# A change to a kernel

A Trainium2 kernel in raw Bass. Each change is traced through the code before it is run; then its result is given, and at the end why.

## The inputs

From the reference program:

~~~python
D_MODEL = 1024
BATCH = 1
SEQ = 1024
DEPTH = 1
DEC_BATCH = 8
DEC_SEQ = 1
PAST_LEN = 8192
PAGE_SIZE = 128
HEAD_DIM = 64
D_MIX = D_MODEL
SSD_HEADS = 8
SSD_D = SSD_HEADS * HEAD_DIM
SSD_GROUPS = 2
SSD_HEADS_PER_GROUP = SSD_HEADS // SSD_GROUPS
SSD_STATE = 128
SSD_CONV = 4
SSD_CONV_CH = SSD_D + 2 * SSD_GROUPS * SSD_STATE
SSD_CHUNK = 128
NSA_HEADS = 8
NSA_KV_HEADS = 2
NSA_GQA = NSA_HEADS // NSA_KV_HEADS
NSA_D = NSA_HEADS * HEAD_DIM
KV_D = NSA_KV_HEADS * HEAD_DIM
CMP_BLOCK = 64
CMP_HIDDEN = 128
SEL_BLOCK = 64
TOP_N = 16
WINDOW = 512
Q_BLOCK = 128
ROT_DIM = HEAD_DIM // 4
ROPE_THETA = 500000.0
N_EXPERTS = 64
TOP_K = 6
N_EXPERT_GROUPS = 8
TOPK_GROUPS = 4
D_EXPERT = 256
D_SHARED = 256
ROUTED_SCALE = 2.5
MOE_BLOCK = 128
DEEPNORM_ALPHA = (2.0 * DEPTH) ** 0.25
DEEPNORM_BETA = (8.0 * DEPTH) ** -0.25
LN_EPS = 1e-5
RMS_EPS = 1e-5
NEG = -1e30
FORCED_SCORE = 1e4
D_IN = sum(IN_SIZES)
kernel_name = 'hymba_ssd_nsa_moe_deepnorm_step'
~~~

The reference program's inputs, by name, type and shape:

~~~text
x_prompt: float32 [1, 1024, 1024]
x_sample: float32 [8, 1, 1024]
cache_kv_cmp: float32 [1, 640, 128, 2, 2, 64]
cache_kv_sel: float32 [1, 640, 128, 2, 2, 64]
page_table: int32 [8, 64]
cache_kv_win: float32 [1, 8, 512, 2, 2, 64]
state_ssm: float32 [1, 8, 8, 64, 128]
state_conv: float32 [1, 8, 3, 1024]
emb_ln_g: float32 [1024]
emb_ln_b: float32 [1024]
w_in: float32 [1, 1024, 2848]
conv_w: float32 [1, 4, 1024]
conv_b: float32 [1, 1024]
dt_bias: float32 [1, 8]
a_log: float32 [1, 8]
d_skip: float32 [1, 8]
ssd_norm_w: float32 [1, 512]
cmp_pe: float32 [1, 2, 64, 64]
cmp_w1: float32 [1, 2, 64, 64, 128]
cmp_b1: float32 [1, 2, 128]
cmp_w2: float32 [1, 2, 128, 64]
cmp_b2: float32 [1, 2, 64]
w_out: float32 [1, 1024, 1024]
ln1_g: float32 [1, 1024]
ln1_b: float32 [1, 1024]
router_w: float32 [1, 1024, 64]
router_bias: float32 [1, 64]
exp_w_gate: float32 [1, 64, 1024, 256]
exp_w_up: float32 [1, 64, 1024, 256]
exp_w_down: float32 [1, 64, 256, 1024]
sh_w_gate: float32 [1, 1024, 256]
sh_w_up: float32 [1, 1024, 256]
sh_w_down: float32 [1, 256, 1024]
ln2_g: float32 [1, 1024]
ln2_b: float32 [1, 1024]
~~~

## The kernel

This version passes the check below. Parts that the changes do not touch are left out, as marked.

~~~python
from contextlib import ExitStack
import numpy as np
import concourse.bass as bass
from concourse import mybir
F32 = mybir.dt.float32
I32 = mybir.dt.int32
U32 = mybir.dt.uint32
ALU = mybir.AluOpType
ACT = mybir.ActivationFunctionType
AX = mybir.AxisListType
P = 128
D = 1024
DC = D // P
SEQ = 1024
NT = SEQ // P
NS = 8
# ... lines 17 to 26 left out
ALPHA = 2.0 ** 0.25
# ... lines 28 to 39 left out
    def sb(name, shape, dt=F32):
        t = ctx.enter_context(nc.sbuf_tensor(name, shape, dt))
        return t
    k.ident = sb("ident", [P, P])
    k.mask_le = sb("mask_le", [P, P])
    k.ones = sb("ones", [P, P])
# ... lines 46 to 49 left out
        def sb(name, shape, dt=F32):
            return ctx.enter_context(nc.sbuf_tensor(name, shape, dt))
        def ps(name, shape):
            return ctx.enter_context(nc.psum_tensor(name, shape, F32))
        def sem(name):
            k.sems.append(ctx.enter_context(nc.semaphore(name)))
            return k.sems[-1]
        w = sb("w_in_sb", [P, DC, D_IN])
        room = k.room
        gain, bias, xin, xn = (room[:, i * D:(i + 1) * D] for i in range(4))
        hT = room[:, 4 * D:5 * D].rearrange("p (c r) -> p c r", r=P)
# ... lines 61 to 64 left out
        stats, mv, rstd = sb("stats", [P, 2, 6]), sb("mv", [P, 2]), sb("rstd", [P, 2])
# ... lines 66 to 68 left out
        pT = ps("pT", [P, 2, 512])
# ... lines 70 to 72 left out
        consts, x_loaded, x_taken = sem("consts"), sem("x_loaded"), sem("x_taken")
        stats_ready, rstd_ready, xn_ready, xn_stored = sem("stats_ready"), sem("rstd_ready"), sem("xn_ready"), sem("xn_stored")
        hT_in_psum, hT_ready = sem("hT_in_psum"), sem("hT_ready")
# ... lines 76 to 296 left out
    def sb(name, shape, dt=F32):
        return ctx.enter_context(nc.sbuf_tensor(name, shape, dt))
# ... lines 299 to 303 left out
    def sb(name, shape, dt=F32):
        return ctx.enter_context(nc.sbuf_tensor(name, shape, dt))
    k.xbcT, k.xbcS = sb("xbcT", [P, DC, 3 + SEQ]), sb("xbcS", [P, DC, NS])
    k.cw, k.cb = sb("conv_w_sb", [P, DC, 4]), sb("conv_b_sb", [P, DC])
def alloc_room(nc, ctx, k):
# ... lines 309 to 311 left out
    k.w_out = room.rearrange("p (c n) -> p c n", c=DC)
    k.w1_loaded, k.w_out_loaded = (ctx.enter_context(nc.semaphore(n)) for n in ("w1_loaded", "w_out_loaded"))
def ssd(nc, k, d):
    with ExitStack() as ctx:
        def sb(name, shape, dt=F32):
            return ctx.enter_context(nc.sbuf_tensor(name, shape, dt))
        def ps(name, shape):
            return ctx.enter_context(nc.psum_tensor(name, shape, F32))
        def sem(name):
            k.sems.append(ctx.enter_context(nc.semaphore(name)))
            return k.sems[-1]
# ... lines 323 to 347 left out
        pR = ps("ssd_pR", [P, 2, 512])
        consts, z_loaded, silu_done = sem("ssd_consts"), sem("z_loaded"), sem("silu_done")
        conv_done, sp_v, sp_a, pr_ready, sums_done = sem("conv_done"), sem("sp_v"), sem("sp_a"), sem("pr_ready"), sem("sums_done")
        staged, in_psum, d_ready, exp_ready, m_ready = sem("staged"), sem("chunk_in_psum"), sem("d_ready"), sem("exp_ready"), sem("m_ready")
        yoff_done, ydiag_done, state_done, h_ready, xd_ready = (sem(n) for n in ("yoff_done", "ydiag_done", "state_done", "h_ready", "xd_ready"))
# ... lines 353 to 417 left out
        def _(v):
# ... lines 419 to 486 left out
            def norm(R, n):
                v.wait_ge(rms_ready, n + 1)
                for gr in range(2):
                    cols = slice(gr * 256, gr * 256 + 256)
                    nc.vector.scalar_tensor_tensor(out=y2[0:R, cols], in0=y2[0:R, cols], scalar=ms[0:R, 2 + gr:3 + gr],
                                                   in1=normw[0:R, cols], op0=ALU.mult, op1=ALU.mult)
                v.drain().then_inc(y_ready, 1)
# ... lines 494 to 675 left out
def compress(nc, k, d):
    with ExitStack() as ctx:
        def sb(name, shape, dt=F32):
            return ctx.enter_context(nc.sbuf_tensor(name, shape, dt))
        def ps(name, shape):
            return ctx.enter_context(nc.psum_tensor(name, shape, F32))
        def sem(name):
            k.sems.append(ctx.enter_context(nc.semaphore(name)))
            return k.sems[-1]
# ... lines 685 to 693 left out
        consts = sem("cmp_consts")
# ... lines 695 to 730 left out
        def _(sp):
# ... lines 732 to 739 left out
            def step(b, h, x, n, last):
                sp.wait_ge(pages_used[x], n + 1)
                load_pages(sp, b, h, x, SP_PAGES, pages_loaded)
            groups(sp, step)
        @block.gpsimd
        def _(g):
            g.wait_ge(pt_loaded, 16)
            def step(b, h, x, n, last):
                g.wait_ge(pages_used[x], n + 1)
                load_pages(g, b, h, x, POOL_PAGES, pool_pages_loaded)
# ... lines 750 to 757 left out
        def _(pe):
# ... lines 759 to 781 left out
            def step(b, h, x, n, last):
                pe.wait_ge(pages_loaded[x], n * direct + direct + (PROMPT_DMAS if x == PX else 0))
                pe.wait_ge(pool_pages_loaded[x], n * pool + pool)
                pe.wait_ge(hid_ready[h], b + 1)
                layer1(x, h, lambda c, kv: cached[x][:, c, kv], 4 * GP)
                if h == 0 and not (isinstance(b, int) and b == 0):
                    layer2(b - 1)
# ... lines 789 to 791 left out
        def _(act):
# ... lines 793 to 795 left out
            def silu(h, npages):
                for kv in range(2):
                    src = ph[h][:, kv * P:kv * P + 4 * npages].rearrange("f (gb h) -> f h gb", h=2)
                    nc.scalar.activation(hid[h][:, kv, :, 0:2 * npages], src, ACT.Silu, bias=b1p[:, kv:kv + 1])
                act.drain().then_inc(hid_ready[h], 1)
# ... lines 801 to 808 left out
            def step(b, h, x, n, last):
                act.wait_ge(pages_used[x], n + 2)
                act.wait_ge(kv_in_psum, b + 1)
                silu(h, GP)
                with (act.If(last) if last is not None else ExitStack()):
                    load_pages(act, b + 1 + h, 1 - h, x, ACT_PAGES, pages_loaded)
# ... lines 815 to 836 left out
def attend(nc, k, d):
    with ExitStack() as ctx:
        def sb(name, shape, dt=F32):
            return ctx.enter_context(nc.sbuf_tensor(name, shape, dt))
        def ps(name, shape):
            return ctx.enter_context(nc.psum_tensor(name, shape, F32))
        def sem(name):
            k.sems.append(ctx.enter_context(nc.semaphore(name)))
            return k.sems[-1]
        V = [sb(f"v_rows{br}", [P, NT, P]) for br in range(2)]
        K = [k.kselT, k.kwinT]
        WK = (WIN_T + 1) * P
# ... lines 849 to 861 left out
        pT = ps("att_pT", [P, 2, 512])
        pO = [ps(f"att_pO{gr}", [P, 512]) for gr in range(2)]
        consts = sem("att_consts")
# ... lines 865 to 920 left out
        def _(pe):
# ... lines 922 to 937 left out
            def turn(s, gr):
                n = keys(pairs[s][0], pairs[s][2])
                pe.wait_ge(exped[gr], s + 1)
                before = s if gr else s - 1
                if before >= 0:
                    pe.wait_ge(copied_a[1 - gr], before + 1)
                    if wide_until(before):
                        pe.wait_ge(copied_b[1 - gr], wide_until(before))
                for i in range(n // P):
                    mm = nc.tensor.transpose(pT[:, i // 4, (i % 4) * P:(i % 4 + 1) * P], Sm[s % 2][gr][:, i * P:(i + 1) * P],
                                             k.ident[:])
                mm.then_inc(turned_[gr], 1)
# ... lines 950 to 989 left out
        def _(v):
# ... lines 991 to 1006 left out
            def mask_and_max(s, gr):
# ... lines 1008 to 1010 left out
                mask = mask_win[:, 0:WK] if br and n == WK else mask_sel[:, SEQ - n:SEQ]
# ... lines 1012 to 1035 left out
            hs = Pc[:].rearrange("p t (h j) -> p t h j", j=16)
# ... lines 1037 to 1107 left out
QR = 32
PIECES = [None, (0, 0), (0, 1), (1, 0), (1, 1)]
def sample(nc, k, d):
    with ExitStack() as ctx:
        def sb(name, shape, dt=F32):
            return ctx.enter_context(nc.sbuf_tensor(name, shape, dt))
        def ps(name, shape):
            return ctx.enter_context(nc.psum_tensor(name, shape, F32))
        def sem(name):
            k.sems.append(ctx.enter_context(nc.semaphore(name)))
            return k.sems[-1]
# ... lines 1119 to 1127 left out
        half, idxf, idx = sb("half", [P, 2]), sb("idxf", [P, 2, 2]), sb("idx", [P, 4], U32)
# ... lines 1129 to 1140 left out
        pA, pB, pC, pD = (ps(f"smp_p{c}", [P, 512]) for c in "ABCD")
        pWin, pSel, pL, pM = (ps(n, [P, 512]) for n in ("pv_window", "pv_selected", "sums", "maxima"))
        consts, dve, pe_, act_ = sem("smp_consts"), sem("smp_dve"), sem("smp_pe"), sem("smp_act")
# ... lines 1144 to 1148 left out
        idx_ready, shifted, expd, new_rows, stored, y_ready = (
# ... lines 1150 to 1202 left out
        def _(pe):
# ... lines 1204 to 1218 left out
            nc.tensor.transpose(pC[:, 2 * P:2 * P + 64], sP[:], k.ident[0:64, 0:64]).then_inc(pe_, 1)
# ... lines 1220 to 1233 left out
            for n, sel in enumerate(PIECES):
                hs, u, rows = (2, 0, QR + 1) if sel is None else (1, n % 2, QR)
                pe.wait_ge(local_max, n + 1)
                nc.tensor.transpose(pM[0:4 * hs, 0:P], m[:, 0:hs].rearrange("p h c -> p (h c)"), k.ident[:]).then_inc(max_turned, 1)
                pe.wait_ge(max_joined, n + 1)
                nc.tensor.transpose(pM[:, P:P + 4 * hs], mtx[0:4 * hs].rearrange("p a b -> p (a b)"),
                                    k.ident[0:4 * hs, 0:4 * hs]).then_inc(max_spread, 1)
# ... lines 1241 to 1258 left out
        def _(act):
# ... lines 1260 to 1262 left out
            for n, sel in enumerate(PIECES):
                act.wait_ge(shifted, n + 2)
                hs, rows = (2, QR + 1) if sel is None else (1, QR)
                nc.scalar.activation(S[:, 0:hs, :, 0:rows], S[:, 0:hs, :, 0:rows], ACT.Exp, scale=SCALE).then_inc(expd, 1)
            act.wait_ge(shifted, len(PIECES) + 2)
            nc.scalar.activation(wj[:], wj[:], ACT.Exp, scale=SCALE).then_inc(expd, 1)
        @block.vector
        def _(v):
# ... lines 1271 to 1335 left out
            def piece(n, u, heads, rows):
                hs = len(heads)
# ... lines 1338 to 1406 left out
            for q in range(2):
                for gr in range(2):
                    src = pSel[0:32, (gr * 2 + q) * P + gr * HD:(gr * 2 + q) * P + gr * HD + HD]
# ... lines 1410 to 1425 left out
NE, TOPK, NGRP, KGRP = 64, 6, 8, 4
NBLK = (NTOK * TOPK + NE * (P - 1)) // P + 1
MIN_BLK = NTOK * TOPK // P
FE = 256
def alloc_routing(nc, ctx, k):
    def sb(name, shape, dt=F32):
        return ctx.enter_context(nc.sbuf_tensor(name, shape, dt))
# ... lines 1433 to 1435 left out
def route(nc, k, d):
    with ExitStack() as ctx:
        def sb(name, shape, dt=F32):
            return ctx.enter_context(nc.sbuf_tensor(name, shape, dt))
        def ps(name, shape):
            return ctx.enter_context(nc.psum_tensor(name, shape, F32))
        def sem(name):
            k.sems.append(ctx.enter_context(nc.semaphore(name)))
            return k.sems[-1]
        wr = sb("router_sb", [P, DC, P])
# ... lines 1446 to 1455 stand in the diff
        g8, gs, gt, gi, gif = sb("grp_top", [P, 8, 8]), sb("grp_score", [P, 8]), sb("grp_sorted", [P, 8]), sb("grp_idx", [P, 8], U32), sb("grp_idx_f", [P, 8])
        gk, keep = sb("grp_oh", [P, 8, KGRP]), sb("grp_keep", [P, 8])
        et, ei, ef = sb("exp_top", [P, 8]), sb("exp_idx", [P, 8], U32), sb("exp_choice", [P, NT + 1, TOPK])
        io64, lt, thr = sb("iota64", [P, NE]), sb("mask_lt", [P, P]), sb("block_starts", [P, 16])
        oh, ohw = sb("choice_oh", [P, TOPK, NE]), sb("choice_prod", [P, TOPK, NE])
        ws = sb("w_sum", [P, 2])
        mask, pre, dst = sb("chosen", [P, NT + 1, NE]), sb("tokens_before", [P, NT + 1, NE]), sb("dest_all", [P, NT + 1, NE])
        cmp_, nbl, incl = sb("cnt_cmp", [P, NE, 16]), sb("n_blocks_e", [P, NE]), sb("blocks_incl", [P, NE])
# ... lines 1464 to 1470 left out
        ip, ble, be = sb("iota_p", [P, 1]), sb("blk_cmp", [P, NE]), sb("blk_expert", [P, 1])
        half_counts = sb("half_counts", [1, NE])
        io128 = sb("slot_in_block", [P, P])
# ... lines 1474 to 1516 stand in the diff
                              (sgu[:, :, FE:2 * FE], d["sh_up"].rearrange("(c p) n -> p c n", p=P)),
# ... lines 1518 to 1527 stand in the diff
            g.memset(mhalf[:], -0.5)
            g.drain()
            def inv_std(t, R):
                g.wait_ge(stats_ready, t + 1)
                nc.gpsimd.tensor_tensor(rstd[0:R, 0:1], mv[0:R, 1:2], eps[0:R, :], ALU.add)
                g.drain()
                nc.gpsimd.tensor_tensor(rstd[0:R, 1:2], rstd[0:R, 0:1], mhalf[0:R, :], ALU.pow).then_inc(rstd_ready, 1)
            with g.Fori(0, NT) as t:
                inv_std(t, P)
# ... lines 1537 to 1634 stand in the diff
            v.wait_ge(consts, 16 * 13)
            v.drain()
            nc.vector.tensor_scalar(tokf[:], tokf[:], 1.0, None, ALU.add)
# ... lines 1638 to 1672 stand in the diff
                v.drain()
                nc.vector.reciprocal(sc_[0:R], sc_[0:R])
                v.drain()
                nc.vector.tensor_tensor(bi[0:R], sc_[0:R], rbias[0:R], ALU.add)
# ... lines 1677 to 1708 left out
                nc.vector.tensor_tensor(oh[0:R], i3, e3(ef[0:R, bass.ds(t, 1)].rearrange("p a c -> p c a"), [R, TOPK, NE]),
                                        ALU.is_equal)
                v.drain()
                nc.vector.tensor_reduce(mask[0:R, bass.ds(t, 1)].rearrange("p a e -> p (a e)"),
                                        oh[0:R].rearrange("p c e -> p e c"), AX.X, ALU.add)
                nc.vector.tensor_tensor(ohw[0:R], oh[0:R], e3(sc_[0:R].rearrange("p (a e) -> p a e", a=1), [R, TOPK, NE]), ALU.mult)
                v.drain().then_inc(r_free, 1)
# ... lines 1716 to 1718 left out
                nc.vector.tensor_reduce(ws[0:R, 0:1], wt, AX.X, ALU.add)
                v.drain()
                nc.vector.reciprocal(ws[0:R, 1:2], ws[0:R, 0:1])
# ... lines 1722 to 1749 stand in the diff
                src = pO[:, 0, t * NE:(t + 1) * NE] if t < 8 else pO[:, 1, 0:NE]
                nc.vector.tensor_tensor(pre[:, t + 1], pre[:, t], src, ALU.add)
# ... lines 1752 to 1758 stand in the diff
            nc.vector.tensor_reduce(nbl[:], cmp_[:], AX.X, ALU.add)
            v.drain()
            nc.vector.tensor_tensor_scan(incl[:], k.ones[:, 0:NE], nbl[:], 0.0, ALU.mult, ALU.add)
            v.drain()
            nc.vector.tensor_tensor(nbl[:], incl[:], nbl[:], ALU.subtract)
            nc.vector.tensor_scalar(ble[:], incl[:], ip[:, 0:1], None, ALU.is_le)
            v.drain()
            nc.vector.tensor_reduce(be[:], ble[:], AX.X, ALU.add)
            nc.vector.tensor_scalar(nbl[:], nbl[:], float(P), None, ALU.mult)
            v.drain()
            nc.vector.tensor_scalar(be[:], be[:], float(NE - 1), None, ALU.min)
# ... lines 1770 to 1775 stand in the diff
                v.drain()
                nc.vector.tensor_tensor(oh[:], oh[:], e3(dst[:, t].rearrange("p (a e) -> p a e", a=1), [P, TOPK, NE]), ALU.mult)
# ... lines 1778 to 1783 stand in the diff
            v.drain()
            nc.vector.tensor_scalar(blkf[:], blkf[:], 12582912.0, None, ALU.subtract)
# ... lines 1786 to 1788 left out
            for t, R in enumerate(rows_of):
                if t >= 2:
                    v.wait_ge(placed, t - 1)
                for c in range(TOPK):
                    nc.vector.tensor_scalar(at_slot[t % 2][0:R, c], io128[0:R], slotf[0:R, t, c:c + 1], None, ALU.is_equal)
                    for a, value in enumerate((tokf[0:R, t:t + 1], chosen_w[0:R, t, c:c + 1])):
# ... lines 1795 to 1800 stand in the diff
            nc.vector.tensor_scalar(half_counts[:, 0:NBLK // 2], io64[0:1, 0:NBLK // 2], 2.0, incl[0:1, NE - 1:NE], ALU.mult, ALU.is_lt)
            v.drain()
            nc.vector.tensor_reduce(ws[0:1, 0:1], half_counts[:, 0:NBLK // 2], AX.X, ALU.add)
            v.drain()
            nc.vector.tensor_tensor(ws[0:1, 1:2], incl[0:1, NE - 1:NE], ws[0:1, 0:1], ALU.subtract)
# ... lines 1806 to 1809 left out
            nc.vector.tensor_copy(k.slot_w[:], pG[:, NBLK:2 * NBLK])
            nc.vector.tensor_scalar(vacant[:], pG[:, 0:NBLK], 0.0, None, ALU.is_equal)
            nc.vector.tensor_scalar(ip[:], ip[:], float(NTOK + 1), None, ALU.add)
            v.drain()
# ... lines 1814 to 1819 stand in the diff
        def sb(name, shape, dt=F32):
            return ctx.enter_context(nc.sbuf_tensor(name, shape, dt))
        def ps(name, shape):
            return ctx.enter_context(nc.psum_tensor(name, shape, F32))
        def sem(name):
            k.sems.append(ctx.enter_context(nc.semaphore(name)))
            return k.sems[-1]
        def two(make, name, *a):
            return [make(f"{name}{u}", *a) for u in range(2)]
        wg, wu, wd = two(sb, "e_gate", [P, DC, FE]), two(sb, "e_up", [P, DC, FE]), two(sb, "e_down", [P, 2, D])
        xg, xT = two(sb, "e_x", [P, D]), two(sb, "e_xT", [P, DC, P])
        gather_rows, add_rows = two(sb, "gather_rows", [P, 1], I32), two(sb, "add_rows", [P, 1], I32)
        sg, hid, hT = two(sb, "e_silu", [P, FE]), two(sb, "e_h", [P, FE]), two(sb, "e_hT", [P, 2, P])
        ysb = two(sb, "e_y", [P, 2, 512])
        pT = ps("e_pT", [P, 2, 512])
        pG, pY = two(ps, "e_pG", [P, 512]), two(ps, "e_pY", [P, 2, 512])
# ... lines 1836 to 1839 left out
        x_turned, xT_act, xT_dve, gu_done, silu_ready, h_ready, down_done, y_act, y_dve = (
            sem(n) for n in ("x_turned", "xT_act", "xT_dve", "e_gu_done", "e_silu_ready", "e_h_ready", "e_down_done", "y_act", "y_dve"))
        h_turned, hT_ready = sem("e_h_turned"), sem("e_hT_ready")
# ... lines 1843 to 1856 left out
        def _(sp):
# ... lines 1858 to 1860 left out
            def load_gate_up(n, u):
                rows = expert_rows(n)
                sp.wait_ge(gu_done, n + 1)
                sp.dma_start(wg[u][:].rearrange("p c f -> p (c f)"), d["exp_gate"][rows]).then_inc(gu_loaded[u], 16)
                sp.dma_start(wu[u][:].rearrange("p c f -> p (c f)"), d["exp_up"][rows]).then_inc(gu_loaded[u], 16)
            def load_down(n, u):
                rows = expert_rows(n)
                sp.wait_ge(down_done, n + 1)
# ... lines 1869 to 1881 left out
        def _(g):
# ... lines 1883 to 1886 left out
            def add(n, u, first=False):
                if not first:
                    g.wait_ge(y_added, n * 16)
                    g.sem_inc(ysb_free, 1)
# ... lines 1891 to 1895 left out
                g.sem_inc(add_begun, 1)
                g.indirect_dma_start(d["acc"], bass.IndirectOffsetOnAxis(add_rows[u][:], 0), ysb[u][:].rearrange("p a b -> p (a b)"),
                                     None, compute_op=ALU.add).then_inc(y_added, 16)
            def pair(i, first):
                for u in range(2):
                    n = i * 2 + u
                    with g.If(nb > n + 3):
# ... lines 1903 to 1905 left out
                        g.sem_inc(gather_begun, 1)
# ... lines 1907 to 1920 left out
        def _(pe):
            pe.sem_inc(x_turned, 2)
            pe.sem_inc(gu_done, 2)
            pe.sem_inc(down_done, 2)
            nb = number_of_blocks(pe)
            def turn(n, i, u):
                pe.wait_ge(gathered[u], i * 16 + 16)
                x8 = xg[u][:].rearrange("s (p c) -> s c p", c=DC)
                for c in range(DC):
                    mm = nc.tensor.transpose(pT[:, c // 4, (c % 4) * P:(c % 4 + 1) * P], x8[:, c], k.ident[:])
                mm.then_inc(x_turned, 1)
            def gate_up(n, i, u):
                pe.wait_ge(xT_act, n + 1)
                pe.wait_ge(xT_dve, n + 1)
                pe.wait_ge(gu_loaded[u], i * 32 + 32)
                for w, at in ((wg, 0), (wu, FE)):
                    for c in range(DC):
                        mm = nc.tensor.matmul(pG[u][:, at:at + FE], xT[u][:, c], w[u][:, c], start=(c == 0), stop=(c == DC - 1))
                mm.then_inc(gu_done, 1)
            def turn_hidden(n, u):
                pe.wait_ge(h_ready, n + 1)
# ... lines 1942 to 1944 left out
            def down(n, i, u):
                pe.wait_ge(hT_ready, n + 1)
                pe.wait_ge(down_loaded[u], i * 16 + 16)
                for h in range(2):
                    for f in range(2):
                        mm = nc.tensor.matmul(pY[u][:, h], hT[u][:, f], wd[u][:, f, h * 512:(h + 1) * 512],
                                              start=(f == 0), stop=(f == 1))
                mm.then_inc(down_done, 1)
# ... lines 1953 to 1969 left out
        def x_half(eng, copy, done, h, n, u):
            eng.wait_ge(x_turned, n + 3)
            copy(xT[u][:, h * 4:h * 4 + 4], pT[:, h].rearrange("p (c r) -> p c r", r=P)).then_inc(done, 1)
        def y_ready(eng, n):
            eng.wait_ge(down_done, n + 3)
            eng.wait_ge(ysb_free, n + 1)
        @block.scalar
        def _(act):
            nb = number_of_blocks(act)
            def silu(n, u):
                act.wait_ge(gu_done, n + 3)
                nc.scalar.activation(sg[u][:], pG[u][:, 0:FE], ACT.Silu).then_inc(silu_ready, 1)
            def hidden_turned(n, u):
                act.wait_ge(h_turned, n + 1)
                nc.scalar.copy(hT[u][:], pG[u][:, 0:FE].rearrange("p (f r) -> p f r", r=P)).then_inc(hT_ready, 1)
# ... lines 1985 to 1988 left out
            def pair(i, first):
                for u in range(2):
                    n = i * 2 + u
                    with act.If(nb > n):
# ... lines 1993 to 1999 left out
                        nc.scalar.activation(ysb[u][:, 0], pY[u][:, 0], ACT.Copy, scale=k.slot_w[:, bass.ds(n, 1)]).then_inc(y_act, 1)
            pairs_of_blocks(act, nb, pair)
        @block.vector
        def _(v):
            v.sem_inc(ysb_free, 2)
            nb = number_of_blocks(v)
            def hidden(n, u):
                v.wait_ge(silu_ready, n + 1)
                nc.vector.tensor_tensor(hid[u][:], sg[u][:], pG[u][:, FE:2 * FE], ALU.mult).then_inc(h_ready, 1)
# ... lines 2009 to 2024 left out
def finish(nc, k, d):
    with ExitStack() as ctx:
        def sb(name, shape, dt=F32):
            return ctx.enter_context(nc.sbuf_tensor(name, shape, dt))
        def sem(name):
            k.sems.append(ctx.enter_context(nc.semaphore(name)))
            return k.sems[-1]
        gain, bias = sb("ln2_g_sb", [P, D]), sb("ln2_b_sb", [P, D])
        acc, out = sb("f_acc", [P, NT + 1, D]), sb("f_out", [P, NT + 1, D])
        stats, mv, rstd = sb("stats2", [P, 2, 2, 6]), sb("mv2", [P, NT + 1, 2]), sb("rstd2", [P, NT + 1])
        shift, eps, mhalf = sb("shift2", [P, NT + 1]), sb("eps2", [P, 1]), sb("mhalf2", [P, 1])
        consts, mv_ready, rstd_ready, shift_ready, normed, scaled, out_ready, out_stored = (
            sem(n) for n in ("f_consts", "f_mv_ready", "f_rstd_ready", "f_shift_ready", "f_normed", "f_scaled", "f_out_ready", "f_out_stored"))
# ... lines 2038 to 2041 left out
        def _(sp):
            for t, R in enumerate(rows):
                sp.dma_start(acc[0:R, t], d["acc"][t * P:t * P + R]).then_inc(acc_loaded[t], 16)
                if t == 0:
                    sp.dma_start(gain[:], bcast(d["ln2_g"], [P, D])).then_inc(consts, 16)
                    sp.dma_start(bias[:], bcast(d["ln2_b"], [P, D])).then_inc(consts, 16)
            for t, R in enumerate(rows):
                sp.wait_ge(out_ready, t + 1)
                dst = d["y_prompt"][t * P:t * P + P] if t < NT else d["y_sample"]
# ... lines 2051 to 2210 left out
        for step in steps[6:]:
# ... lines 2212 to 2221 left out
    for name, shape in FORMS.items():
        d[name] = nc.dram_tensor("o_" + name, shape, F32, kind="ExternalOutput").ap()
    for name, shape in SCRATCH.items():
# ... lines 2225 to 2228 left out
~~~

## The check

Each version is built for the chip and then run in the instruction-level simulator with its race detector on. The run must end, and the outputs must be finite and agree with the reference within bounds. A version can fail by a data race, a semaphore race, a deadlock, NaN or inf, wrong values, a read of memory that it has not written, or a refusal by the build. The simulator fills memory that was never written with NaN and refuses most reads of bytes that still belong to an earlier tile. The race detector takes semaphore waits and drains, with what follows from them, as order. Queue order serves between TensorE's matmuls and transposes, except in the row-tile case below; on another engine it does not order a compute instruction's write after an earlier compute instruction's read, whatever the distance. It also counts as data races, when nothing orders them, two engines on one PSUM bank and 32-partition quadrant, reads included; two matmuls from different row tiles of one tiling mode into one bank and quadrant; and two Pool instructions in which different Q7 cores both read or both write the same 16 partitions, the cores being counted from each operand's start partition. A wait on an engine's compute instruction covers its earlier compute instructions. Most reads of SBUF or PSUM bytes last written under another tensor's name are refused, padding included.

## Change 1, to the kernel above

~~~diff
--- before.py
+++ after.py
@@ -1446,10 +1446,10 @@
         sgu, sd = sb("shared_gu", [P, DC, 2 * FE]), sb("shared_down", [P, 2, D])
         gain, bias, rbias = sb("ln1_g_sb", [P, D]), sb("ln1_b_sb", [P, D]), sb("router_bias_sb", [P, NE])
         mx, xr = sb("mix_tile", [P, D]), sb("res_tile", [P, D])
-        xs = [sb(f"x1_tile{u}", [P, D]) for u in range(2)]
-        acc = sb("acc_tile", [P, D])
-        mT, xT = sb("mixT", [P, DC, P]), sb("x1T", [P, DC, P])
-        hs, eg, hT = sb("sh_h", [P, FE]), sb("sh_e", [P, FE]), sb("sh_hT", [P, 2, P])
+        xs = sb("x1_tiles", [P, NT + 1, D])
+        acc = [sb(f"acc_tile{u}", [P, D]) for u in range(2)]
+        mT, xT = sb("mixT", [P, DC, P]), sb("x1T", [P, NT + 1, DC, P])
+        hs, eg, hT = ([sb(f"{n}{u}", shape) for u in range(2)] for n, shape in (("sh_h", [P, FE]), ("sh_e", [P, FE]), ("sh_hT", [P, 2, P])))
         stats, mv, rstd = sb("stats1", [P, 2, 6]), sb("mv1", [P, 2]), sb("rstd1", [P, 2])
         mhalf, eps = sb("mhalf1", [P, 1]), sb("eps1", [P, 1])
         sc_, bi = sb("scores", [P, NE]), sb("biased", [P, NE])
@@ -1474,43 +1474,29 @@
         pT = ps("r_pT", [P, 2, 512])
         pO, pD = ps("r_pO", [P, 2, 512]), ps("r_pD", [P, 2, 512])
         pRH, pG = ps("r_pRH", [P, 512]), ps("r_pG", [P, 512])
-        pR, pH = pRH[:, 0:P], pRH[:, P:3 * P]
+        pR, pH = pRH[:, 0:P], pD[:, 0, 0:2 * P]
         consts, mix_loaded, xr_loaded, mix_in_psum, mixT_ready, proj_done, in_used = (
             sem(n) for n in ("r_consts", "mix_loaded", "xr_loaded", "mix_in_psum", "mixT_ready", "proj_done", "in_used"))
         stats_ready, rstd_ready, x1_ready, x1_in_psum, x1T_ready, router_done, gu_done = (
             sem(n) for n in ("r_stats", "r_rstd", "x1_ready", "x1_in_psum", "x1T_ready", "router_done", "gu_done"))
-        exp_ready, h_ready, h_in_psum, hT_ready, down_done, acc_ready, acc_stored, r_free = (
-            sem(n) for n in ("r_exp", "sh_h_ready", "sh_h_in_psum", "sh_hT_ready", "sh_down_done", "acc_ready", "acc_stored", "router_read"))
+        silu_ready, h_ready, h_in_psum, hT_ready, down_done, acc_ready, r_free = (
+            sem(n) for n in ("sh_silu_ready", "sh_h_ready", "sh_h_in_psum", "sh_hT_ready", "sh_down_done", "acc_ready", "router_read"))
         dv, pp, choices_ready, placed = (sem(n) for n in ("d_steps", "p_steps", "choice_onehots", "placed"))
-        scores_ready = sem("scores_ready")
-        x1_stored = [sem(f"x1_stored{u}") for u in range(2)]
+        scores_ready, x1_stored, sums_read = sem("scores_ready"), sem("x1_stored"), sem("mask_sums_read")
+        acc_stored = [sem(f"acc_stored{u}") for u in range(2)]
         block = ctx.enter_context(nc.Block())
         rows_of = [P] * NT + [NS]
-        def pipeline(eng, step, begun=False):
-            if not begun:
-                step(-2, -1, 0, P, None, None)
-            step(-1, -1, 1, P, P, None)
-            with eng.Fori(0, NT // 2 - 1) as i:
-                for u in range(2):
-                    step(i * 2 + u, i, u, P, P, P)
-            step(NT - 2, NT // 2 - 1, 0, NS, P, P)
-            step(NT - 1, NT // 2 - 1, 1, None, NS, P)
-            step(NT, NT // 2, 0, None, None, NS)
         @block.sync
         def _(sp):
-            def step(t, i, u, Rm, Rx, Rh):
-                if Rm:
-                    sp.wait_ge(mix_in_psum, t + 3)
-                    sp.dma_start(mx[0:Rm], d["mix"][bass.ds(t * P + 2 * P, Rm)]).then_inc(mix_loaded, 16)
-                    sp.wait_ge(in_used, t + 3)
-                    sp.dma_start(xr[0:Rm], d["xres"][bass.ds(t * P + 2 * P, Rm)]).then_inc(xr_loaded, 16)
-                if Rx:
-                    sp.wait_ge(x1_ready, t + 2)
-                    sp.dma_start(d["x1"][bass.ds(t * P + P, Rx)], xs[1 - u][0:Rx]).then_inc(x1_stored[1 - u], 16)
-                if Rh:
-                    sp.wait_ge(acc_ready, t + 2)
-                    sp.dma_start(d["acc"][bass.ds(t * P, Rh)], acc[0:Rh]).then_inc(acc_stored, 16)
-            step(-2, -1, 0, P, None, None)
+            def load(t):
+                R = rows_of[t]
+                if t:
+                    sp.wait_ge(mix_in_psum, t)
+                sp.dma_start(mx[0:R], d["mix"][t * P:t * P + R]).then_inc(mix_loaded, 16)
+                if t:
+                    sp.wait_ge(in_used, t)
+                sp.dma_start(xr[0:R], d["xres"][t * P:t * P + R]).then_inc(xr_loaded, 16)
+            load(0)
             for dst_, src in ((gain, bcast(d["ln1_g"], [P, D])), (bias, bcast(d["ln1_b"], [P, D])),
                               (rbias, bcast(d["router_bias"], [P, NE])), (wr, d["router_w"].rearrange("(c p) n -> p c n", p=P)),
                               (sgu[:, :, 0:FE], d["sh_gate"].rearrange("(c p) n -> p c n", p=P)),
@@ -1518,10 +1504,17 @@
                               (sd, d["sh_down"].rearrange("(c p) n -> p c n", p=P)), (io64, d["iota"][:, 0:NE]), (io128, d["iota"]),
                               (lt, d["mask_lt"]), (thr, d["block_starts"]), (tokf, d["token_ids"]), (ip, d["iota_p"])):
                 sp.dma_start(dst_[:] if not isinstance(dst_, bass.AP) else dst_, src).then_inc(consts, 16)
-            pipeline(sp, step, begun=True)
-            sp.wait_ge(x1_stored[0], 16 * (NT // 2 + 2))
-            sp.wait_ge(x1_stored[1], 16 * (NT // 2 + 1))
-            sp.wait_ge(acc_stored, 16 * (NT + 2))
+            for t, R in enumerate(rows_of):
+                if t < NT:
+                    load(t + 1)
+                sp.wait_ge(x1_ready, t + 1)
+                sp.dma_start(d["x1"][t * P:t * P + R], xs[0:R, t]).then_inc(x1_stored, 16)
+            for t, R in enumerate(rows_of):
+                sp.wait_ge(acc_ready, t + 1)
+                sp.dma_start(d["acc"][t * P:t * P + R], acc[t % 2][0:R]).then_inc(acc_stored[t % 2], 16)
+            sp.wait_ge(x1_stored, 16 * (NT + 1))
+            sp.wait_ge(acc_stored[0], 16 * (NT // 2 + 1))
+            sp.wait_ge(acc_stored[1], 16 * (NT // 2))
         @block.gpsimd
         def _(g):
             g.memset(eps[:], EPS)
@@ -1537,98 +1530,174 @@
             inv_std(NT, NS)
         @block.tensor
         def _(pe):
-            pe.sem_inc(mix_in_psum, 1)
-            pe.wait_ge(k.w_out_loaded, 16)
-            def turn(src, R, done):
+            def turn(out, src, R, done):
                 for c in range(DC):
-                    mm = nc.tensor.transpose(pT[:, c // 4, (c % 4) * P:(c % 4) * P + R], src[0:R, c * P:(c + 1) * P],
+                    mm = nc.tensor.transpose(out[:, c // 4, (c % 4) * P:(c % 4) * P + R], src[:, c * P:(c + 1) * P],
                                              k.ident[0:R, 0:R])
                 mm.then_inc(done, 1)
-            def step(t, i, u, Rm, Rx, Rh):
-                if Rm:
-                    pe.wait_ge(mix_loaded, t * 16 + 48)
-                    turn(mx, Rm, mix_in_psum)
-                if Rh:
-                    pe.wait_ge(scores_ready, t + 1)
-                    pe.wait_ge(h_ready, t + 1)
+            def turn_mix(t):
+                R = rows_of[t]
+                pe.wait_ge(mix_loaded, 16 * (t + 1))
+                if t:
+                    pe.wait_ge(mixT_ready, t)
+                turn(pT, mx[0:R], R, mix_in_psum)
+            def project_mix(t):
+                R = rows_of[t]
+                pe.wait_ge(mixT_ready, t + 1)
+                if t:
+                    pe.wait_ge(in_used, t)
+                for n in range(2):
+                    for c in range(DC):
+                        mm = nc.tensor.matmul(pO[0:R, n], mT[:, c, 0:R], k.w_out[:, c, n * 512:(n + 1) * 512],
+                                              start=(c == 0), stop=(c == DC - 1))
+                mm.then_inc(proj_done, 1)
+            def turn_x1(t):
+                R = rows_of[t]
+                pe.wait_ge(x1_ready, t + 1)
+                if t:
+                    pe.wait_ge(x1T_ready, t)
+                turn(pD, xs[0:R, t], R, x1_in_psum)
+            def router(t):
+                R = rows_of[t]
+                pe.wait_ge(x1T_ready, t + 1)
+                if t:
+                    pe.wait_ge(scores_ready, t)
+                for c in range(DC):
+                    mm = nc.tensor.matmul(pR[0:R], xT[:, t, c, 0:R], wr[:, c], start=(c == 0), stop=(c == DC - 1))
+                mm.then_inc(router_done, 1)
+            def gate_up(t):
+                R = rows_of[t]
+                if t >= 2:
+                    pe.wait_ge(h_ready, t - 1)
+                for c in range(DC):
+                    mm = nc.tensor.matmul(pT[0:R, t % 2], xT[:, t, c, 0:R], sgu[:, c], start=(c == 0), stop=(c == DC - 1))
+                mm.then_inc(gu_done, 1)
+            def turn_h(t):
+                R = rows_of[t]
+                pe.wait_ge(h_ready, t + 1)
+                if t:
+                    pe.wait_ge(hT_ready, t)
+                else:
+                    pe.wait_ge(sums_read, 1)
+                for c in range(2):
+                    mm = nc.tensor.transpose(pH[:, c * P:c * P + R], hs[t % 2][0:R, c * P:(c + 1) * P], k.ident[0:R, 0:R])
+                mm.then_inc(h_in_psum, 1)
+            def down(t):
+                R = rows_of[t]
+                pe.wait_ge(hT_ready, t + 1)
+                if t:
+                    pe.wait_ge(acc_ready, t)
+                for n in range(2):
                     for c in range(2):
-                        mm = nc.tensor.transpose(pH[:, c * P:c * P + Rh], hs[0:Rh, c * P:(c + 1) * P], k.ident[0:Rh, 0:Rh])
-                    mm.then_inc(h_in_psum, 1)
-                if Rm:
-                    pe.wait_ge(mixT_ready, t + 3)
-                if Rx:
-                    pe.wait_ge(x1_ready, t + 2)
-                    turn(xs[1 - u], Rx, x1_in_psum)
-                if Rh:
-                    pe.wait_ge(hT_ready, t + 1)
-                    pe.wait_ge(acc_ready, t + 1)
-                    for n in range(2):
-                        for c in range(2):
-                            mm = nc.tensor.matmul(pD[0:Rh, n], hT[:, c, 0:Rh], sd[:, c, n * 512:(n + 1) * 512],
-                                                  start=(c == 0), stop=(c == 1))
-                    mm.then_inc(down_done, 1)
-                if Rm:
-                    pe.wait_ge(in_used, t + 3)
-                    for n in range(2):
-                        for c in range(DC):
-                            mm = nc.tensor.matmul(pO[0:Rm, n], mT[:, c, 0:Rm], k.w_out[:, c, n * 512:(n + 1) * 512],
-                                                  start=(c == 0), stop=(c == DC - 1))
-                    mm.then_inc(proj_done, 1)
-                if Rx:
-                    pe.wait_ge(consts, 16 * 13)
-                    pe.wait_ge(x1T_ready, t + 2)
-                    for c in range(DC):
-                        mm = nc.tensor.matmul(pG[0:Rx], xT[:, c, 0:Rx], sgu[:, c], start=(c == 0), stop=(c == DC - 1))
-                    mm.then_inc(gu_done, 1)
-                    for c in range(DC):
-                        mm = nc.tensor.matmul(pR[0:Rx], xT[:, c, 0:Rx], wr[:, c], start=(c == 0), stop=(c == DC - 1))
-                    mm.then_inc(router_done, 1)
-            pipeline(pe, step)
-            pe.wait_ge(dv, 1)
-            m2 = mask[:].rearrange("p t e -> p (t e)")
-            for i, (a, b) in enumerate(((0, 512), (512, (NT + 1) * NE))):
-                nc.tensor.matmul(pT[:, i, 0:b - a], lt[:], m2[:, a:b], start=True, stop=True)
-                mm = nc.tensor.matmul(pO[:, i, 0:b - a], k.ones[:], m2[:, a:b], start=True, stop=True)
-            mm.then_inc(pp, 1)
-            pe.wait_ge(dv, 2)
-            nc.tensor.transpose(pR[0:1], be[:], k.ident[:]).then_inc(pp, 1)
-            for t, R in enumerate(rows_of):
+                        mm = nc.tensor.matmul(pO[0:R, n], hT[t % 2][:, c, 0:R], sd[:, c, n * 512:(n + 1) * 512],
+                                              start=(c == 0), stop=(c == 1))
+                mm.then_inc(down_done, 1)
+            def place(t):
+                R = rows_of[t]
                 pe.wait_ge(choices_ready, t + 1)
                 for c in range(TOPK):
                     mm = nc.tensor.matmul(pG[:, 0:2 * NBLK], at_slot[t % 2][0:R, c],
                                           in_block[t % 2][0:R, c].rearrange("p a n -> p (a n)"),
                                           start=(t == 0 and c == 0), stop=(t == NT and c == TOPK - 1))
                 mm.then_inc(placed, 1)
+            pe.wait_ge(k.w_out_loaded, 16)
+            for a in range(NT + 3):
+                if a <= NT:
+                    turn_mix(a)
+                if a == 2:
+                    pe.wait_ge(consts, 16 * 13)
+                if a >= 2:
+                    router(a - 2)
+                if a == NT + 1:
+                    gate_up(0)
+                if a <= NT:
+                    project_mix(a)
+                if 1 <= a <= NT + 1:
+                    turn_x1(a - 1)
+                if a == NT + 1:
+                    gate_up(1)
+            pe.wait_ge(dv, 1)
+            pe.wait_ge(in_used, NT + 1)
+            m2 = mask[:].rearrange("p t e -> p (t e)")
+            for i, (a, b) in enumerate(((0, 512), (512, (NT + 1) * NE))):
+                nc.tensor.matmul(pD[:, i, 0:b - a], lt[:], m2[:, a:b], start=True, stop=True)
+                mm = nc.tensor.matmul(pO[:, i, 0:b - a], k.ones[:], m2[:, a:b], start=True, stop=True)
+            mm.then_inc(pp, 1)
+            gate_up(2)
+            turn_h(0)
+            gate_up(3)
+            down(0)
+            pe.wait_ge(dv, 2)
+            pe.wait_ge(scores_ready, NT + 1)
+            nc.tensor.transpose(pR[0:1], be[:], k.ident[:]).then_inc(pp, 1)
+            turn_h(1)
+            gate_up(4)
+            down(1)
+            turn_h(2)
+            gate_up(5)
+            down(2)
+            place(0)
+            turn_h(3)
+            gate_up(6)
+            place(1)
+            place(2)
+            down(3)
+            place(3)
+            turn_h(4)
+            gate_up(7)
+            place(4)
+            place(5)
+            down(4)
+            place(6)
+            turn_h(5)
+            gate_up(8)
+            place(7)
+            place(8)
+            down(5)
+            for t in range(6, NT + 1):
+                turn_h(t)
+                down(t)
         @block.scalar
         def _(act):
-            def turned(dst, R, done):
+            def turned(dst, src, R, done):
                 for n in range(2):
-                    nc.scalar.copy(dst[:, n * 4:n * 4 + 4, 0:R], pT[:, n, :].rearrange("p (c r) -> p c r", r=P)[:, :, 0:R])
+                    last = nc.scalar.copy(dst[:, n * 4:n * 4 + 4, 0:R], src[:, n, :].rearrange("p (c r) -> p c r", r=P)[:, :, 0:R])
                 act.drain().then_inc(done, 1)
-            def step(t, i, u, Rm, Rx, Rh):
-                if Rm:
-                    act.wait_ge(mix_in_psum, t + 4)
-                    turned(mT, Rm, mixT_ready)
-                if Rh:
-                    act.wait_ge(h_in_psum, t + 1)
-                    nc.scalar.copy(hT[:, :, 0:Rh], pH.rearrange("p (c r) -> p c r", r=P)[:, :, 0:Rh]).then_inc(hT_ready, 1)
-                if Rx:
-                    act.wait_ge(x1_in_psum, t + 2)
-                    turned(xT, Rx, x1T_ready)
-                    act.wait_ge(gu_done, t + 2)
-                    nc.scalar.activation(eg[0:Rx], pG[0:Rx, 0:FE], ACT.Exp, scale=-1.0).then_inc(exp_ready, 1)
-                    act.wait_ge(router_done, t + 2)
-                    act.wait_ge(r_free, t + 2)
-                    nc.scalar.activation(sc_[0:Rx], pR[0:Rx, 0:NE], ACT.Exp, scale=-1.0).then_inc(scores_ready, 1)
-            pipeline(act, step)
+            def silu(t):
+                R = rows_of[t]
+                act.wait_ge(gu_done, t + 1)
+                if t >= 2:
+                    act.wait_ge(h_ready, t - 1)
+                nc.scalar.activation(eg[t % 2][0:R], pT[0:R, t % 2, 0:FE], ACT.Silu).then_inc(silu_ready, 1)
+            def hidden_turned(t):
+                R = rows_of[t]
+                act.wait_ge(h_in_psum, t + 1)
+                if t >= 2:
+                    act.wait_ge(down_done, t - 1)
+                nc.scalar.copy(hT[t % 2][:, :, 0:R], pH.rearrange("p (c r) -> p c r", r=P)[:, :, 0:R]).then_inc(hT_ready, 1)
+            for a in range(NT + 3):
+                if a <= NT:
+                    act.wait_ge(mix_in_psum, a + 1)
+                    if a:
+                        act.wait_ge(proj_done, a)
+                    turned(mT, pT, rows_of[a], mixT_ready)
+                if a >= 2:
+                    t, R = a - 2, rows_of[a - 2]
+                    act.wait_ge(router_done, t + 1)
+                    if t:
+                        act.wait_ge(r_free, t)
+                    nc.scalar.activation(sc_[0:R], pR[0:R, 0:NE], ACT.Exp, scale=-1.0).then_inc(scores_ready, 1)
+                if 1 <= a <= NT + 1:
+                    act.wait_ge(x1_in_psum, a)
+                    turned(xT[:, a - 1], pD, rows_of[a - 1], x1T_ready)
+            for t in range(3):
+                silu(t)
+            for t in range(NT + 1):
+                hidden_turned(t)
+                if t + 3 <= NT:
+                    silu(t + 3)
         @block.vector
         def _(v):
-            v.sem_inc(in_used, 1)
-            v.sem_inc(acc_ready, 1)
-            v.sem_inc(r_free, 1)
-            v.sem_inc(x1_stored[0], 16)
-            v.sem_inc(x1_stored[1], 16)
-            v.sem_inc(acc_stored, 16)
             v.memset(mask[:], 0.0)
             v.memset(ef[:], 0.0)
             v.memset(chosen_w[:], 0.0)
@@ -1638,35 +1707,38 @@
             v.drain()
             def e3(ap, shape):
                 return bcast(ap, shape)
-            def norm(t, half, xs, stored, R):
+            def norm(t, R):
                 v.wait_ge(proj_done, t + 1)
                 v.wait_ge(xr_loaded, t * 16 + 16)
-                v.wait_ge(stored, half * 16 + 16)
-                nc.vector.scalar_tensor_tensor(out=xs[0:R], in0=xr[0:R], scalar=ALPHA, in1=pO[0:R].rearrange("p a b -> p (a b)"),
+                x = xs[0:R, t]
+                nc.vector.scalar_tensor_tensor(out=x, in0=xr[0:R], scalar=ALPHA, in1=pO[0:R].rearrange("p a b -> p (a b)"),
                                                op0=ALU.mult, op1=ALU.add)
                 v.drain().then_inc(in_used, 1)
                 for i in range(2):
-                    nc.vector.bn_stats(stats[0:R, i, :], xs[0:R, i * 512:(i + 1) * 512])
+                    nc.vector.bn_stats(stats[0:R, i, :], x[:, i * 512:(i + 1) * 512])
                 v.drain()
                 nc.vector.bn_aggr(mv[0:R, :], stats[0:R])
                 v.drain().then_inc(stats_ready, 1)
+                nc.vector.scalar_tensor_tensor(out=x, in0=x, scalar=mv[0:R, 0:1], in1=gain[0:R, :], op0=ALU.subtract, op1=ALU.mult)
+                v.drain()
                 v.wait_ge(rstd_ready, t + 1)
-                nc.vector.tensor_scalar(xs[0:R, :], xs[0:R, :], mv[0:R, 0:1], rstd[0:R, 1:2], ALU.subtract, ALU.mult)
-                v.drain()
-                nc.vector.tensor_tensor(xs[0:R, :], xs[0:R, :], gain[0:R, :], ALU.mult)
-                v.drain()
-                nc.vector.tensor_tensor(xs[0:R, :], xs[0:R, :], bias[0:R, :], ALU.add)
+                nc.vector.scalar_tensor_tensor(out=x, in0=x, scalar=rstd[0:R, 1:2], in1=bias[0:R, :], op0=ALU.mult, op1=ALU.add)
                 v.drain().then_inc(x1_ready, 1)
-            def hidden(t, R):
-                v.wait_ge(exp_ready, t + 1)
-                nc.vector.tensor_scalar(eg[0:R], eg[0:R], 1.0, None, ALU.add)
-                v.drain()
-                nc.vector.reciprocal(eg[0:R], eg[0:R])
-                v.drain()
-                nc.vector.tensor_tensor(hs[0:R], eg[0:R], pG[0:R, 0:FE], ALU.mult)
-                v.drain()
-                nc.vector.tensor_tensor(hs[0:R], hs[0:R], pG[0:R, FE:2 * FE], ALU.mult)
+            def product(t):
+                R = rows_of[t]
+                v.wait_ge(silu_ready, t + 1)
+                if t >= 2:
+                    v.wait_ge(h_in_psum, t - 1)
+                nc.vector.tensor_tensor(hs[t % 2][0:R], eg[t % 2][0:R], pT[0:R, t % 2, FE:2 * FE], ALU.mult)
                 v.drain().then_inc(h_ready, 1)
+            def add_shared(t):
+                R = rows_of[t]
+                v.wait_ge(down_done, t + 1)
+                if t >= 2:
+                    v.wait_ge(acc_stored[t % 2], 16 * (t // 2))
+                nc.vector.scalar_tensor_tensor(out=acc[t % 2][0:R], in0=xs[0:R, t], scalar=ALPHA,
+                                               in1=pO[0:R].rearrange("p a b -> p (a b)"), op0=ALU.mult, op1=ALU.add)
+                v.drain().then_inc(acc_ready, 1)
             def choose(t, R):
                 v.wait_ge(scores_ready, t + 1)
                 nc.vector.tensor_scalar(sc_[0:R], sc_[0:R], 1.0, None, ALU.add)
@@ -1722,28 +1794,20 @@
                 v.drain()
                 nc.vector.tensor_scalar(wt, wt, ws[0:R, 1:2], 2.5, ALU.mult, ALU.mult)
                 v.drain()
-            def add_shared(t, xs, R):
-                v.wait_ge(down_done, t + 1)
-                v.wait_ge(acc_stored, t * 16 + 16)
-                nc.vector.scalar_tensor_tensor(out=acc[0:R], in0=xs[0:R], scalar=ALPHA, in1=pD[0:R].rearrange("p a b -> p (a b)"),
-                                               op0=ALU.mult, op1=ALU.add)
-                v.drain().then_inc(acc_ready, 1)
-            def step(t, i, u, Rm, Rx, Rh):
-                if Rh:
-                    add_shared(t, xs[u], Rh)
-                if Rm:
-                    norm(t + 2, i + 1, xs[u], x1_stored[u], Rm)
-                if Rx:
-                    hidden(t + 1, Rx)
-                    choose(t + 1, Rx)
-            pipeline(v, step)
+            for a in range(NT + 3):
+                if a >= 2:
+                    choose(a - 2, rows_of[a - 2])
+                if a <= NT:
+                    norm(a, rows_of[a])
             v.drain().then_inc(dv, 1)
+            product(0)
+            product(1)
             v.wait_ge(pp, 1)
             TE = (NT + 1) * NE
             d2 = dst[:].rearrange("p t e -> p (t e)")
             p2 = pre[:].rearrange("p t e -> p (t e)")
-            nc.vector.tensor_copy(d2[:, 0:512], pT[:, 0])
-            nc.vector.tensor_copy(d2[:, 512:TE], pT[:, 1, 0:TE - 512])
+            nc.vector.tensor_copy(d2[:, 0:512], pD[:, 0])
+            nc.vector.tensor_copy(d2[:, 512:TE], pD[:, 1, 0:TE - 512])
             v.memset(pre[:, 0], 0.0)
             v.drain()
             for t in range(NT):
@@ -1752,7 +1816,7 @@
                 v.drain()
             nc.vector.tensor_tensor(d2, d2, p2, ALU.add)
             nc.vector.tensor_tensor(ble[:], pre[:, NT], pO[:, 1, 0:NE], ALU.add)
-            v.drain()
+            v.drain().then_inc(sums_read, 1)
             nc.vector.tensor_tensor(cmp_[:], e3(ble[:].rearrange("p (e a) -> p e a", a=1), [P, NE, 16]),
                                     e3(thr[:].rearrange("p (a j) -> p a j", a=1), [P, NE, 16]), ALU.is_gt)
             v.drain()
@@ -1770,6 +1834,7 @@
             v.drain().then_inc(dv, 1)
             nc.vector.tensor_tensor(dst[:], dst[:], e3(nbl[:].rearrange("p (a e) -> p a e", a=1), [P, NT + 1, NE]), ALU.add)
             v.drain()
+            product(2)
             for t in range(NT + 1):
                 nc.vector.tensor_tensor(oh[:], e3(io64[:].rearrange("p (a e) -> p a e", a=1), [P, TOPK, NE]),
                                         e3(ef[:, t].rearrange("p (c a) -> p c a", a=1), [P, TOPK, NE]), ALU.is_equal)
@@ -1778,6 +1843,11 @@
                 v.drain()
                 nc.vector.tensor_reduce(dstf[:, t], oh[:], AX.X, ALU.add)
                 v.drain()
+                if t == 4:
+                    product(3)
+                    add_shared(0)
+            product(4)
+            add_shared(1)
             nc.vector.tensor_scalar(blkf[:], dstf[:], 1.0 / P, (P - 1) / (2.0 * P), ALU.mult, ALU.subtract)
             v.drain()
             nc.vector.tensor_scalar(blkf[:], blkf[:], 12582912.0, None, ALU.add)
@@ -1795,6 +1865,10 @@
                         last = nc.vector.tensor_scalar(in_block[t % 2][0:R, c, a], io128[0:R, 0:NBLK], blkf[0:R, t, c:c + 1],
                                                        value, ALU.is_equal, ALU.mult)
                 last.then_inc(choices_ready, 1)
+                if t in (1, 4, 6, 8):
+                    n = (1, 4, 6, 8).index(t)
+                    product(n + 5)
+                    add_shared(n + 2)
             v.wait_ge(pp, 2)
             nc.vector.tensor_copy(k.plan[:, 0:NBLK], pR[0:1, 0:NBLK])
             nc.vector.tensor_copy(k.plan[:, P - 1:P], incl[0:1, NE - 1:NE])
@@ -1814,6 +1888,8 @@
             nc.vector.tensor_scalar(vacant[:], vacant[:], ip[:, 0:1], -1.0, ALU.mult, ALU.add)
             v.drain()
             nc.vector.tensor_tensor(k.toks[:, 0:NBLK], vacant[:], pG[:, 0:NBLK], ALU.add)
+            for t in range(6, NT + 1):
+                add_shared(t)
 GROUP = 8
 def experts(nc, k, d):
     with ExitStack() as ctx:
~~~

### Trace

**Step 1. Diff, in order.**
- Buffers: `xs` becomes `[P, 9, D]`, `acc` two tiles, `xT` `[P, 9, DC, P]`, and `hs/eg/hT` two each.
- PSUM: `pH` moves from `pRH` to `pD` bank 0, columns 0:256.
- Semaphores: `silu_ready` replaces `exp_ready`, `sums_read` is new, `x1_stored` becomes one, and `acc_stored` becomes two. The initial `sem_inc`s go.
- SP: unrolled loads, x1 stores, then acc stores.
- PE: a mix/x1/router phase, mask sums into `pD` and `pO`, then shared-expert work interleaved with `place`.
- ACT: the same phase, then `silu` and `hidden_turned`, with Silu replacing Exp.
- DVE: `choose(a-2)` then `norm(a)`, a fused norm, and `product`/`add_shared` spread over the routing code.

**Step 2. Does SBUF still fit?** Bytes per partition:
- sgu 16384, sd 8192, wr 4096, gain+bias 8192, rbias 256, mx+xr 8192: 45312.
- xs 36864, acc 8192, mT 4096, xT 36864, hs/eg/hT 6144: 137472.
- Small statistics, scores, group and expert tiles, iota64, lt, thr: about 2240, giving 139712.
- oh+ohw 3072, ws 8, mask/pre/dst 6912, cmp_ 4096, nbl+incl 512: 154312.
- NTOK=1032 and NBLK = 14320//128+1 = 112. If the omitted tiles are float32, at_slot takes 6144, in_block 10752, and the [P,9,6] tiles and others about 1350: 172558.
- ip, ble, be, half_counts, io128: about 1030, giving 173588.
- w_out 32768, ident/mask_le/ones 1536, toks/slot_w/plan about 1408: 209300.

The Trainium skill's SBUF page gives about 208 KiB usable, or 212992. That leaves about 3.7 KB, and the omitted allocations prevent an exact figure. This fits on the printed lines but stays a risk.

**Step 3. SP and the first phase.** `load(1)` waits `mix_in_psum` 1 before overwriting `mx` and `in_used` 1 before `xr`. PE `turn_mix(1)` waits `mix_loaded` 32 and `mixT_ready` 1, the latter after ACT's drain of its `pT` reads. `project_mix(1)` waits `mixT_ready` 2 and `in_used` 1, so `pO` is free. ACT rewrites `mT` at a=1 only after `proj_done` 1. At a=5, DVE `choose(3)` needs `scores_ready` 4. Behind that stand ACT's `mix_in_psum` 6 and `proj_done` 5, and PE's `router(3)` on `x1T_ready` 4, which ACT made at a=4. `load(5)` is issued in SP iteration 4 after `x1_ready` 4, from `norm(3)`. There is no cycle. The last trips, a=9 and 10, give `router(7)`, `router(8)` and `turn_x1(8)`, whose inputs all exist.

**Step 4. Removed seeds.** ACT used to wait `r_free` tile+1 with a seed of 1; it now waits tile `t` without one, with t=0 skipped. `in_used`, `acc_ready` and the stores shift likewise. `in_used` reaches 9, matching PE's `NT + 1`. The constants list has 13 DMAs, matching `16 * 13`; PE waits for it at a=2, ahead of its first use in `router(0)`.

**Step 5. Norm.** (x-mean)·gain, drain, then ·rstd+bias is the same algebra. Could Pool still read `mv` when the next `bn_aggr` writes it? DVE has waited `rstd_ready` t+1, on the `pow` that follows the read. DVE's read of `rstd` ends at a drain before the next `stats_ready`. Both close.

**Step 6. pT becomes gate/up space.** `gate_up(0)` at a=9 follows `project_mix(8)`, which waited `mixT_ready` 9, so ACT has left `pT`. `silu(0)` and `product(0)` share bank 0, ordered by `silu_ready` 1. `gate_up(2)` waits `h_ready` 1 and `silu(2)` waits `gu_done` 3. Neighbouring tiles alternate banks, and within one bank these waits order the engines. `eg` is protected by `h_ready` t-1, `hs` by `h_in_psum` t-1, and `hT` by `down_done` t-1.

**Step 7. Is pD reused too early?** Mask matmuls overwrite it after `router(8)` waited `x1T_ready` 9, so ACT's reads are finished. `pO` is covered by `in_used` 9. DVE copies `pD` and reads `pO`, then `v.drain().then_inc(sums_read, 1)`. `turn_h(0)` waits `sums_read` 1 before writing `pH` in `pD` bank 0, and `down(0)` follows on PE, so `pO` is covered as well. DVE never reads `pD` afterwards, so ACT's `pH` reads meet only PE, which waits `hT_ready` t.

**Step 8. pRH and pG.** The `be` transpose waits `scores_ready` 9, so ACT is out of `pRH`. `pG` now belongs to `place` alone, with `start` only at its first matmul; the interleaved matmuls use other banks, so its has-written bits survive. The wait ahead of DVE's read of `pG` is in omitted lines.

**Step 9. Hand-scheduled tail, sought for a deadlock.**
- PE `gate_up(4)` needs `product(2)`, which needs `silu(2)` and `turn_h(0)`: both earlier.
- `down(1)` needs `add_shared(0)`, after `product(3)`. That needs `h_in_psum` 2 from `turn_h(1)`, earlier, and `silu(3)`, which follows `hidden_turned(0)`.
- `product(4)` needs `turn_h(2)`, right behind `down(1)`, whose `acc_ready` 1 precedes it.
- DVE t=1: `product(5)` needs `turn_h(3)`, after `place(0)`, which needs `choices_ready` 1. Present.
- DVE t=4 needs `placed` 3, and PE runs `place(1)` and `place(2)` before `down(3)`. `place(2)` needs DVE t=2, past `add_shared(2)`, which needs `down(2)`: earlier. `product(6)` needs `turn_h(4)`, behind `place(3)`, ready.
- t=6 needs `placed` 5 (`place(4)`). `product(7)` needs `turn_h(5)`, behind `place(6)`, which needs `choices_ready` 7, incremented before the product. `gate_up(7)` precedes it.
- t=8 needs `placed` 7. `product(8)` needs `turn_h(6)`, behind `place(8)` and `down(5)`; `choices_ready` 9 and `acc_ready` 5 are present. `add_shared(5)` then frees `down(6)`.
- The last `add_shared` 6 to 8 alternate with `down`, and `h_ready` is already 9.

Every tile gets one product (0..8) and one add (0..8). The order completes.

**Step 10. Stores.** `acc[0]` is stored for t=0,2,4,6,8, so 80 = `16 * (NT // 2 + 1)`; `acc[1]` reaches 64. `add_shared(8)` waits `acc_stored[0]` 64, four stores. Each store follows completion of its slot's predecessor, so no partial counts mix. `x1_stored` has several stores in flight, but its only wait is the full 144, which partial completions cannot meet.

**Step 11. Operands and shapes.** `product` and `add_shared` have one PSUM input each. Matmul outputs are at most 512 columns. `xs[0:R, t]` is `[R, D]`. For t=8 every read of `xs`, `xT`, `hs`, `eg`, `hT` and `acc` is limited to R=8, as are the writes. ACT Silu from PSUM to float32 SBUF is legal, and it computes gate·sigmoid(gate) as the old chain did. Same-engine chains on DVE keep their drains; `product` after the last `choices_ready` touches other bytes.

**Step 12. Weighing.** No race, stuck wait or value error was found. The riskiest new access is `turn_h(0)` into `pD` bank 0, closed by `pe.wait_ge(sums_read, 1)` after DVE's drain. The remaining doubt is the SBUF margin with unseen tiles, then a slip in the tail order. The forecast is a pass.

Verdict before the run: it passes the check (chance of passing: 80 in 100).

### Result

The version passed the check. It also gave the right result on a Trainium2 chip.

## Why change 1 passed

A near version failed with a semaphore race:

~~~text
SemaphoreRace: DVE (I-13886) waits for semaphore $255 acc_stored >= 16, which can be met by SP (I-12243) (incremented it to 16) and also by SP (I-12245) (incremented it to 32): on hardware the wait may pass after either.
~~~

From that version to this one:

~~~diff
--- before.py
+++ after.py
@@ -1480,9 +1480,9 @@
         stats_ready, rstd_ready, x1_ready, x1_in_psum, x1T_ready, router_done, gu_done = (
             sem(n) for n in ("r_stats", "r_rstd", "x1_ready", "x1_in_psum", "x1T_ready", "router_done", "gu_done"))
-        silu_ready, h_ready, h_in_psum, hT_ready, down_done, acc_ready, acc_stored, r_free = (
-            sem(n) for n in ("sh_silu_ready", "sh_h_ready", "sh_h_in_psum", "sh_hT_ready", "sh_down_done", "acc_ready", "acc_stored",
-                             "router_read"))
+        silu_ready, h_ready, h_in_psum, hT_ready, down_done, acc_ready, r_free = (
+            sem(n) for n in ("sh_silu_ready", "sh_h_ready", "sh_h_in_psum", "sh_hT_ready", "sh_down_done", "acc_ready", "router_read"))
         dv, pp, choices_ready, placed = (sem(n) for n in ("d_steps", "p_steps", "choice_onehots", "placed"))
         scores_ready, x1_stored, sums_read = sem("scores_ready"), sem("x1_stored"), sem("mask_sums_read")
+        acc_stored = [sem(f"acc_stored{u}") for u in range(2)]
         block = ctx.enter_context(nc.Block())
         rows_of = [P] * NT + [NS]
@@ -1512,7 +1512,8 @@
             for t, R in enumerate(rows_of):
                 sp.wait_ge(acc_ready, t + 1)
-                sp.dma_start(d["acc"][t * P:t * P + R], acc[t % 2][0:R]).then_inc(acc_stored, 16)
+                sp.dma_start(d["acc"][t * P:t * P + R], acc[t % 2][0:R]).then_inc(acc_stored[t % 2], 16)
             sp.wait_ge(x1_stored, 16 * (NT + 1))
-            sp.wait_ge(acc_stored, 16 * (NT + 1))
+            sp.wait_ge(acc_stored[0], 16 * (NT // 2 + 1))
+            sp.wait_ge(acc_stored[1], 16 * (NT // 2))
         @block.gpsimd
         def _(g):
@@ -1735,5 +1736,5 @@
                 v.wait_ge(down_done, t + 1)
                 if t >= 2:
-                    v.wait_ge(acc_stored, 16 * (t - 1))
+                    v.wait_ge(acc_stored[t % 2], 16 * (t // 2))
                 nc.vector.scalar_tensor_tensor(out=acc[t % 2][0:R], in0=xs[0:R, t], scalar=ALPHA,
                                                in1=pO[0:R].rearrange("p a b -> p (a b)"), op0=ALU.mult, op1=ALU.add)
~~~

The most fragile place is the reuse of `acc`. `add_shared(2)` overwrites `acc[0]` while SP's stores of tiles 0 and 1 can both be in flight, since SP waits only for `acc_ready`.

The near version counted every store on one `acc_stored`. DVE's `v.wait_ge(acc_stored, 16 * (t - 1))` asks 16 at t=2. The message says that SP I-12243 (to 16) and I-12245 (to 32) can both meet that wait; likely they are the stores of tiles 0 and 1. The DMA skill page gives the rule: a DMA's increments come from engines that finish independently, so two in flight on one semaphore can fill each other's count, and each in-flight slot needs its own semaphore.

Here `.then_inc(acc_stored[t % 2], 16)` counts per slot, and `v.wait_ge(acc_stored[t % 2], 16 * (t // 2))` asks 16 at t=2 and 64 at t=8. Slot 0's next store needs `acc_ready` from the very `add_shared` that waits, so only earlier stores of that slot can supply the count. The final waits are 80 and 64, the full totals of five and four stores. `x1_stored` stays shared but is waited only at its full 144.

The other delicate spot, `pH` in `pD` bank 0, is held by `pe.wait_ge(sums_read, 1)` after DVE's drain.

The trace in hindsight. The forecast was right. Step 10 decided it: "Each store follows completion of its slot's predecessor", with 80, 64 and 144 recounted correctly. The tail order in step 9 also recounts: each product, add, turn and placement finds its increment earlier in the order. Step 2 rested on an assumed float32 for left-out tiles; the result settles that the kernel fits, though not the 209300-byte figure. Step 8 left the wait before DVE's read of `pG` to omitted lines; the pass shows the check found no race there.

To carry over. When a single buffer becomes a rotating pair stored by DMA, check that no store of the other slot can fill the count of a wait before reuse; a shared completion semaphore is sound for several in flight only when each increment that a wait does not count is ordered after that wait or after the increments it counts, as at its full total, where none is left uncounted.
